# A change to a kernel

A Trainium2 kernel in raw Bass. Each change is traced through the code before it is run; then its result is given, and at the end why.

## The inputs

From the reference program:

~~~python
D_MODEL = 1024
BATCH = 1
SEQ = 128
DEPTH = 1
DEC_BATCH = 1
DEC_SEQ = 1024
PAST_LEN = 256
GRID_W = 64
D_MIX = D_MODEL
POOL_W = D_MIX // 2
POOL_WINDOWS = (2, 4, 8, 16)
N_POOL_GROUPS = 4
POOL_GROUP_DIM = POOL_W // N_POOL_GROUPS
MLSTM_W = D_MIX - POOL_W
MLSTM_HEADS = 4
MLSTM_HEAD_DIM = MLSTM_W // MLSTM_HEADS
QK_CONV_W = 3
CHUNK = 64
D_FF = 2816
N_GATE_COLS = 4 * MLSTM_HEADS
IN_COLS = POOL_W + 4 * MLSTM_W + N_GATE_COLS
ALPHA = (2.0 * DEPTH) ** 0.25
BETA = (8.0 * DEPTH) ** -0.25
LN_EPS = 1e-5
kernel_name = 'hybrid_pool_mlstm_diffusion_step'
_drawn_inputs = setup_inputs
def setup_inputs(seed: int = 0) -> dict:
    key = jax.random.key(seed)
    ks = jax.random.split(key, 26)
    f32 = jnp.float32
    def nrm(k, shape, s):
        return jax.random.normal(k, shape, f32) * s
    H, DH = MLSTM_HEADS, MLSTM_HEAD_DIM
    gate_base = jnp.array([0.0, 3.0, 0.0, 3.0], f32)[None, :, None]
    return {
        'x_prompt': nrm(ks[0], (BATCH, SEQ, D_MODEL), 1.0),
        'x_sample': nrm(ks[1], (DEC_BATCH, DEC_SEQ, D_MODEL), 1.0),
        'c': nrm(ks[2], (DEC_BATCH, D_MODEL), 1.0),
        'state_C': nrm(ks[3], (DEC_BATCH, DEPTH, 2, H, DH, DH), DH ** -0.5),
        'state_n': nrm(ks[4], (DEC_BATCH, DEPTH, 2, H, DH), 0.5),
        'state_m': nrm(ks[5], (DEC_BATCH, DEPTH, 2, H), 1.0),
        'c_ctx': nrm(ks[6], (D_MODEL,), 1.0),
        'w_ada': nrm(ks[7], (DEPTH, D_MODEL, 6 * D_MODEL), D_MODEL ** -0.5),
        'b_ada': nrm(ks[8], (DEPTH, 6 * D_MODEL), 0.02),
        'w_in': nrm(ks[9], (DEPTH, D_MODEL, IN_COLS), D_MODEL ** -0.5),
        'b_gates': (gate_base + nrm(ks[10], (DEPTH, 4, H), 0.5)).reshape(DEPTH, N_GATE_COLS),
        'w_qk_conv': nrm(ks[11], (DEPTH, QK_CONV_W, 2 * MLSTM_W), QK_CONV_W ** -0.5),
        'hn_g': 1.0 + nrm(ks[12], (DEPTH, MLSTM_W), 0.05),
        'w_pool': nrm(ks[13], (DEPTH, N_POOL_GROUPS, POOL_GROUP_DIM, POOL_GROUP_DIM), POOL_GROUP_DIM ** -0.5),
        'pool_scale': 1.0 + nrm(ks[14], (DEPTH, POOL_W), 0.05),
        'w_out': nrm(ks[15], (DEPTH, D_MIX, D_MODEL), BETA * D_MIX ** -0.5),
        'ln1_g': 1.0 + nrm(ks[16], (DEPTH, D_MODEL), 0.05),
        'ln1_b': nrm(ks[17], (DEPTH, D_MODEL), 0.02),
        'w_up': nrm(ks[18], (DEPTH, D_MODEL, 2 * D_FF), D_MODEL ** -0.5),
        'w_dw': nrm(ks[19], (DEPTH, 3, 3, D_FF), 1.0 / 3.0),
        'b_dw': nrm(ks[20], (DEPTH, D_FF), 0.02),
        'w_down': nrm(ks[21], (DEPTH, D_FF, D_MODEL), BETA * D_FF ** -0.5),
        'ln2_g': 1.0 + nrm(ks[22], (DEPTH, D_MODEL), 0.05),
        'ln2_b': nrm(ks[23], (DEPTH, D_MODEL), 0.02),
    }
def setup_inputs(seed=0):
    import zlib
    import numpy as np
    out = dict(_drawn_inputs(seed))
    spreads = {}
    factors = {'state_C': 8.0,
     'state_n': 8.0,
     'state_m': 8.0,
     'hn_g': 8.0,
     'pool_scale': 4.685,
     'ln1_b': 2.748,
     'b_dw': 8.0,
     'ln2_b': 2.913}
    for name, (base, spread) in spreads.items():
        noise = np.random.default_rng([zlib.crc32(name.encode()), seed]).standard_normal(out[name].shape)
        drawn = base * np.exp(spread * noise) if base else spread * noise
        out[name] = __import__('jax').numpy.asarray(drawn.astype(out[name].dtype))
    for name, factor in factors.items():
        out[name] = (out[name] * factor).astype(out[name].dtype)
    return out
~~~

## The kernel

This version passes the check below. Parts that the changes do not touch are left out, as marked.

~~~python
import concourse.bass as bass
from concourse import mybir
import numpy as np
from contextlib import ExitStack
F32 = mybir.dt.float32
F32R = mybir.dt.float32r
ALU = mybir.AluOpType
ACT = mybir.ActivationFunctionType
P = 128
DM = 1024
KT = DM // P
LAT, CTX = 1024, 128
T = LAT + CTX
# ... lines 14 to 22 left out
FT = FF // P
# ... lines 24 to 27 left out
UC = 512
RAWN = 4
# ... lines 30 to 34 left out
U_UP = U_OUT + KT * 2
N_PLAIN = 2
U_S = U_UP + 4 * N_PLAIN
N_PROD = 7
N_BODY = 4
U_DOWN = U_S + N_PROD * (FT - N_PLAIN)
BODIES = (FT - N_PLAIN) // N_BODY
assert BODIES * N_BODY == FT - N_PLAIN and U_UP % 4 == 0 and U_DOWN % 4 == 0
TH = T // 2
TC = TH // 2
U_END = U_DOWN + NG * FT * 2
GU = 2 * FT
DRING = 8
POOL_KT = 5
USRING = 4
# ... lines 50 to 52 left out
AB = AC // P
KH = KT // 2
ADA1_BLOCKS = (2, 0, 3, 1)
ROW_BLOCKS = (0, 1)
# ... lines 57 to 91 left out
def layer(nc, x_prompt, x_sample, c, state_C, state_n, state_m, c_ctx, w_ada, b_ada, w_in, b_gates,
          w_qk_conv, hn_g, w_pool, pool_scale, w_out, ln1_g, ln1_b, w_up, w_dw, b_dw, w_down,
          ln2_g, ln2_b, inv_count, y_prompt, y_sample, new_C, new_n, new_m, scan_rows, gate_rows, pool_out, x1_rows, u_rows):
    with ExitStack() as stack, nc.allow_non_contiguous_dma(reason="normaliser column of the state, stabiliser rows"):
# ... lines 96 to 104 left out
        raw = place("raw", [P, RAWN, UC])
# ... lines 106 to 216 left out
        wsum = place("wsum", [P, 4, UC])
# ... lines 218 to 227 left out
        raw3b = in_row("raw3b", 1, 2, [P, UC])
# ... lines 229 to 255 left out
        def xslot(n):
            slot = n % 4
            return (whi[:, slot, :], wlo[:, slot, :]) if slot < 2 else (xhi[:, slot - 2, :], xlo[:, slot - 2, :])
        def dslot(n):
            slot = (n - U_DOWN) % DRING
            return xslot(slot) if slot < 4 else (dhi[:, slot - 4, :], dlo[:, slot - 4, :])
        def uslot(kt):
            slot = kt % USRING
            return (us_row[slot][0][:, :], us_row[slot][1][:, :]) if slot < 2 else (ushi2[:, slot - 2, :], uslo2[:, slot - 2, :])
# ... lines 265 to 269 left out
        PRODUCTS = ((PA, [x[:, low, first] for x in H2], ("raw", 0)),
                    (PC, [x[:, 0, :, :] for x in (thi, tlo)], ("sum", 0)),
                    (PB, [x[:, 1, :, :] for x in (thi, tlo)], ("sum", 1)),
                    (PA, [x[:, high, first] for x in H2], ("raw", 1)),
                    (PB, [x[:, 2, :, :] for x in (thi, tlo)], ("sum", 2)),
                    (PC, [x[:, high, second] for x in H2], ("sum", 3)),
                    (PB, [x[:, 3, :, :] for x in (thi, tlo)], ("raw", 3)))
        def block_of(jj, n):
            kind, q = PRODUCTS[n][2]
            if kind == "sum":
                return wsum[:, q, :]
            return raw3b[:, :] if q == 3 and jj % 2 else raw[:, q, :]
# ... lines 282 to 284 left out
        raw_in = [sem(f"raw_in{b}") for b in range(RAWN)]
        whi_ready, wlo_dve, wlo_pool, pe_unit = sem("whi_ready"), sem("wlo_dve"), sem("wlo_pool"), sem("pe_unit")
# ... lines 287 to 336 left out
        (val_copied, wsum_ready), V_0 = pe_s, NT
# ... lines 338 to 372 left out
        def lo_ready(n):
            pool_up, dve_down = U_OUT + 1 - U_LO, U_LO + 2 * KT - 1
            if n < U_LO:
                return wlo_dve, n + 1
            if n < U_OUT:
                return wlo_pool, n - U_LO + 1
            if n == U_OUT + 1:
                return wlo_pool, pool_up
            if n < U_UP:
                return wlo_dve, U_LO + max(n - U_OUT, 1)
            if n < U_DOWN:
                return wlo_pool, pool_up + n - U_UP + 1
            return ((wlo_pool, pool_up + n - U_UP + 1) if n < U_DOWN + 2 * POOL_KT else
                    (wlo_dve, dve_down + n - U_DOWN - 2 * POOL_KT + 1))
# ... lines 387 to 392 left out
        def wait_lo(eng, n):
            eng.wait_ge(*lo_ready(n))
        def wait_raw_free(eng, n):
            if n >= RAWN:
                wait_lo(eng, n - RAWN)
        def s_unit(b, jj, n):
            return N_BODY * N_PROD * b + (U_S + N_PROD * jj + n)
        def s_lo(b, jj, n):
            return N_BODY * N_PROD * b + (lo_ready(U_S + N_PROD * jj + n)[1])
        def raw_done(r):
            return 16 * (U_S // RAWN + FT - N_PLAIN + r // RAWN + 1)
        def h_bank(ck):
            return 5 if ck < LT else 7
        def raw_wait(eng, n):
            eng.wait_ge(raw_in[n % RAWN], 16 * (n // RAWN + 1))
# ... lines 408 to 410 left out
        def _(sp):
            ada_v = w_ada[0].rearrange("(k p) n -> p k n", p=P)
            def load_ada1(i):
                if i >= ADA1_RING:
                    sp.wait_ge(acc1_ready, 1)
                blk, half = ADA1_BLOCKS[i // 2], i % 2
                sp.dma_start(adaw1[:, i % ADA1_RING, :, :], ada_v[:, half * KH:(half + 1) * KH, blk * AC:(blk + 1) * AC]
# ... lines 418 to 423 left out
            def load_proj(n):
                wait_raw_free(sp, n)
                tile, half = proj_unit(n)
                col = proj_col(tile)
                sp.dma_start(raw[:, n % RAWN, :].rearrange("p (k n) -> p k n", k=KH),
                             proj_v[:, half * KH:(half + 1) * KH, col:col + P]
                             ).then_inc(raw_in[n % RAWN], 16)
# ... lines 431 to 461 left out
            for n in range(2 * NPROJ):
                if n + RAWN < U_OUT:
                    load_proj(n + RAWN)
                while pairs < N_ADA2 * KT // 2 and 2 * (pairs - 1) <= (0, 0, 2, 4, ADA_FIRST)[min(n, 4)] + ada_done(n - 1) - ADA_FIRST:
                    blk, pair = 4 + pairs // 4, pairs % 4
                    if pairs >= 2:
                        sp.wait_ge(ada_used, pairs - 1)
                    sp.dma_start(adaw[:, pairs % 2, :, :], ada_v[:, 2 * pair:2 * pair + 2, blk * AC:(blk + 1) * AC]
# ... lines 470 to 502 left out
            def load_out(n):
# ... lines 504 to 506 left out
                sp.dma_start(raw[:, n % RAWN, :], w_out[0, k * P:(k + 1) * P, half * UC:(half + 1) * UC]
                             ).then_inc(raw_in[n % RAWN], 16)
            for s in range(NSTEP):
                if s + 1 < NSTEP:
                    scan_load(s + 1)
                n = 2 * NPROJ + s + RAWN
                if n < U_OUT:
                    load_proj(n)
                elif n < U_OUT + RAWN:
# ... lines 516 to 540 left out
            load_x(2)
            sp.wait_ge(pe_hT, NT)
            for row, vector in enumerate((ln1_g, ln1_b)):
                sp.dma_start(lnrows[:, row, :], vector[0].partition_broadcast(P)).then_inc(ln_in, 16)
            for n in range(U_OUT + 12, U_UP):
                load_out(n)
            sp.wait_ge(mixlo_ready, NG)
            load_x(3)
            up_v = w_up[0].rearrange("(k p) n -> p k n", p=P)
            def load_up(i, col):
                for q in range(4):
                    if i is None:
                        wait_raw_free(sp, U_UP + q)
                    else:
                        free, count = lo_ready(U_UP + q)
                        sp.wait_ge(free, 4 * i + (count - RAWN))
                    unit = up_v[:, (q % 2) * KT // 2:(q % 2 + 1) * KT // 2, bass.ds(col + (FF if q < 2 else 0), P)]
                    sp.dma_start(raw[:, q, :].rearrange("p (k n) -> p k n", k=KT // 2), unit).then_inc(raw_in[q], 16)
            def load_block(q, col, dst):
                unit = up_v[:, (q % 2) * KT // 2:(q % 2 + 1) * KT // 2, bass.ds(col + (FF if q < 2 else 0), P)]
                sp.dma_start(dst.rearrange("p (k n) -> p k n", k=KT // 2), unit).then_inc(raw_in[q], 16)
            load_up(None, 0)
            for t in range(NT):
                if t == NT - 1:
                    load_up(1, P)
                store_x1(t)
                if t + 4 < NT:
                    load_x(t + 4)
            for q in range(4):
                wait_lo(sp, U_UP + 4 + q)
                load_block(q, P * N_PLAIN, raw[:, q, :])
            def store_u(i, par, count):
                sp.wait_ge(u_ready, count)
                sp.dma_start(u_rows[bass.ds(P * i, P), :], ub[:, par, :]).then_inc(u_out[par], 16)
            def up_loads(b, jj, blk=None):
                col = N_BODY * P * b + P * (N_PLAIN + jj + 1)
                sp.wait_ge(wsum_ready, 4 * N_BODY * b + (V_0 + 4 * jj + 3))
                if jj == 0 and blk == 0:
                    sp.wait_ge(pe_unit, U_S)
                for q in (2, 0):
                    load_block(q, col, raw[:, q, :])
                load_block(3, col, raw[:, 3, :] if jj % 2 else raw3b[:, :])
                sp.wait_ge(wlo_pool, s_lo(b, jj, 3))
                load_block(1, col, raw[:, 1, :])
                if blk is not None:
                    m = N_BODY * b + jj
                    sp.wait_ge(ada3_used, N_BODY * b + (jj + 1))
                    sp.dma_start(adaw2[:, :], w_ada[0, bass.ds(P * m - blk * DM, P), 5 * DM + blk * AC:5 * DM + (blk + 1) * AC]
                                 ).then_inc(ada3_in, 16)
                store_u(N_BODY * b + (N_PLAIN + jj - 1), (jj + 1) % 2, N_BODY * b + (N_PLAIN + jj))
            store_u(0, 0, 1)
            for blk in range(N_ADA3):
                with sp.Fori(2 * blk, 2 * blk + 2) as b:
                    for jj in range(N_BODY):
                        up_loads(b, jj, blk)
            for jj in range(N_BODY - 1):
                up_loads(BODIES - 1, jj)
            def load_down(q, row, free, count):
                sp.wait_ge(free, count)
                sp.dma_start(raw[:, q, :], w_down[0, bass.ds(row, P), (q % 2) * UC:(q % 2 + 1) * UC]).then_inc(raw_in[q], 16)
            def load_u(g, kt, slot):
                sp.dma_start(ur[slot][:, :], u_rows[bass.ds(P * kt, P), grp(g)]).then_inc(ur_in[slot], 16)
            def load_kt(g, r):
                load_down(r % 4, r // 2 * P, *lo_ready(U_DOWN + g * GU + r - RAWN))
                if r % 2:
                    sp.wait_ge(*ulo_ready(g * FT + r // 2 - 2))
                    load_u(g, r // 2, r // 2 % 2)
            for q in (0, 2):
                load_down(q, q // 2 * P, wsum_ready, V_0 + 4 * (FT - N_PLAIN))
            load_down(3, P, wsum_ready, V_0 + 4 * (FT - N_PLAIN))
            load_down(1, 0, *lo_ready(U_DOWN - N_PROD + 3))
            for par in both:
                sp.wait_ge(u_out[par], UO_0 + 16)
            load_u(0, 0, 0)
            sp.wait_ge(pe_ada, N_ADA1 + N_ADA2 + 1)
            load_u(0, 1, 1)
            store_u(FT - 2, FT % 2, FT - 1)
            sp.wait_ge(growT_ready, 3)
            sp.dma_start(gate_rows, growT2[:, :]).then_inc(gate_out, 16)
            for b in range(4):
                sp.wait_ge(y_out[b], 16 * times(b))
            def load_z(t):
                sp.wait_ge(y_out[t % 4], 16 * (t // 4 + times(t % 4)))
                sp.dma_start(zt[:, t % 4, :], x1_rows[t]).then_inc(y_in[t % 4], 16)
            def store_y(t):
                sp.wait_ge(z_ready, t + 1)
                sp.dma_start(x_rows(y_sample, y_prompt, t), zt[:, t % 4, :]).then_inc(y_out[t % 4], 16)
            for g in range(NG):
                n0, kt0 = U_DOWN + g * GU, g * FT
                if g == 0:
                    for r in range(4, 16):
                        load_kt(g, r)
                    store_u(FT - 1, (FT - 1) % 2, FT)
                def pairs_of(begin, end):
                    with sp.Fori(begin, end) as pair:
                        for q in range(4):
                            free, count = lo_ready(n0 + 16 + q)
                            load_down(q, pair * (2 * P) + q // 2 * P, free, 4 * pair + (count - 16 - RAWN))
                            if q % 2:
                                free, count = ulo_ready(kt0 + 8 + q // 2)
                                sp.wait_ge(free, 2 * pair + (count - 8 - 2))
                                sp.dma_start(ur[q // 2][:, :], u_rows[bass.ds(pair * (2 * P) + q // 2 * P, P), grp(g)]
                                             ).then_inc(ur_in[q // 2], 16)
                if g:
                    for r in range(12):
# ... lines 646 to 683 left out
        def _(pe):
# ... lines 685 to 704 left out
            def ada1_cols(j):
# ... lines 706 to 708 left out
                for b in range(AB):
                    blk = ROW_BLOCKS[j] * AB + b
                    last = nc.tensor.transpose(ps[:, 7, 2 * blk:2 * blk + 2], arow[:, j % 2, b * P:(b + 1) * P],
                                               ident[0:2, 0:2])
                return last
            def acc_cols(bank, col, acc):
                for b in range(AB):
                    for w in both:
                        last = mm(ps[:, bank, col + 2 * b:col + 2 * b + 2], acc[w][:, b * P:(b + 1) * P], pick[:, w, :],
# ... lines 718 to 795 left out
            def gate_job(kind):
# ... lines 797 to 800 left out
                elif kind == "grow":
# ... lines 802 to 805 left out
                elif kind == "mcol":
                    pe.wait_ge(mrow_ready, 1)
                    mm(ps[:, 7, 0:1], mrow[0:1, :], one11[0:1, :], start=True, stop=True).then_inc(pe_mcol, 1)
                elif kind == "tok":
# ... lines 810 to 872 left out
            def k_transposes(s, d):
# ... lines 874 to 876 left out
                elif s >= 1:
# ... lines 878 to 883 left out
            def numerators(s, d):
                ck = scan_chunks(s)[d]
                pe.wait_ge(p_ready[d], s + 1)
                if s < LT:
# ... lines 888 to 893 left out
                    elif s >= 1:
# ... lines 895 to 1012 left out
            for i in range(2, NT):
# ... lines 1014 to 1017 left out
                for j in range(2 * KT):
# ... lines 1019 to 1023 left out
                    elif j == 2 * KT - 1:
# ... lines 1025 to 1052 left out
            def plain_tile():
                for q in range(4):
# ... lines 1055 to 1057 left out
                    if q == 2:
                        pe.wait_ge(val_copied, V_0 + 1)
# ... lines 1060 to 1066 left out
            def seven(b, jj, aux=None):
                j, done = N_BODY * b, jj + 1
                for n, (bank, (b_hi, b_lo), _) in enumerate(PRODUCTS):
                    pe.wait_ge(wlo_pool, s_lo(b, jj, n))
                    if n == 0:
                        pe.wait_ge(g_out, j + (N_PLAIN + jj))
                    elif n == 1:
                        pe.wait_ge(val_copied, V_0 + N_PLAIN)
                        pe.wait_ge(c12_added, j + (A_0 + jj))
                    elif n == 2:
                        pe.wait_ge(x1_copied, j + (X_0 + done))
                    elif n == 4:
                        pe.wait_ge(x2_copied, j + (X_0 + done))
                    elif n == 5:
                        pe.wait_ge(x5_copied, j + (C_0 + done))
                    elif n == 6:
                        pe.wait_ge(c22_added, j + (C_0 + done))
                    if n in (1, 2):
                        pe.wait_ge(tlo_pool, L_0 + n)
                    elif n in (4, 6):
                        pe.wait_ge(tlo_dve, L_0 + 2)
                    if aux is not None and n == 5:
                        aux()
                    hi_w, lo_w = xslot(N_PROD * jj + n)
                    for c_ in range(2):
                        for k in range(KH):
                            ks, cols = slice(k * P, (k + 1) * P), slice(c_ * TC, (c_ + 1) * TC)
                            out = ps[:, bank + c_, 0:TC]
                            mm(out, hi_w[:, ks], b_hi[:, k, cols], start=(n < 2 and k == 0), stop=False, skip_group_check=True)
                            mm(out, hi_w[:, ks], b_lo[:, k, cols], start=False, stop=False, skip_group_check=True)
                            last = mm(out, lo_w[:, ks], b_hi[:, k, cols], start=False, stop=(k == KH - 1),
                                      skip_group_check=True)
                    last.then_inc(pe_unit, 1)
            plain_tile()
            with pe.Fori(0, BODIES - 1) as b:
                for jj in range(N_BODY):
                    seven(b, jj)
            def ada3_cols():
                pe.wait_ge(g_out, FT - N_BODY + 1)
# ... lines 1106 to 1109 left out
            def gate_rows2():
                pe.wait_ge(g_out, FT - N_BODY + 3)
                nc.tensor.transpose(ps[0:2 * KT, 0, AUX:AUX + P], adaT[:, A_G2:A_G2 + KT, :].rearrange("p k w -> p (k w)"),
                                    ident[:, :]).then_inc(pe_grows, 1)
            for jj in range(N_BODY):
# ... lines 1115 to 1118 left out
                seven(BODIES - 1, jj, {0: ada3_cols, 2: gate_rows2}.get(jj))
# ... lines 1120 to 1127 left out
            for g in range(NG):
                n0, kt0 = U_DOWN + g * GU, g * FT
                if g == 0:
                    for i in range(GT):
                        pe.wait_ge(*((g_out, FT), (val_copied, V_0 + FT), (c12_added, A_0 + FT - N_PLAIN))[i])
                        for r in range(4):
                            if i == 0:
                                pe.wait_ge(*lo_ready(n0 + r))
# ... lines 1136 to 1140 left out
                else:
                    for r in range(4):
                        pe.wait_ge(*lo_ready(n0 + r))
                        if r % 2 == 0:
                            pe.wait_ge(*ulo_ready(kt0 + r // 2))
                        for i in range(GT):
                            if r < 2 and GT * g + i >= 4:
                                pe.wait_ge(down_used, GT * g + i - 3)
                            elif r < 2 and GT * g + i == 3:
# ... lines 1150 to 1152 left out
                def double(step):
                    for j in range(8):
                        r = 4 + j
                        ready, count = lo_ready(n0 + 12 + j)
# ... lines 1157 to 1163 left out
                if g == 0:
                    for j in range(8):
                        r = 4 + j
                        pe.wait_ge(*lo_ready(n0 + r))
# ... lines 1168 to 1174 left out
                for i in range(GT):
                    very_last = g == NG - 1 and i == GT - 1
                    rs = range(GU - 8, GU)
                    for r in sorted(rs, key=lambda r: r % 2) if very_last else rs:
                        if i == 0:
                            pe.wait_ge(*lo_ready(n0 + r))
# ... lines 1181 to 1185 left out
                        elif i == GT - 1 and not very_last:
# ... lines 1187 to 1190 left out
        def _(act):
            link = chain(act, act_chain)
            fn = nc.scalar.activation
            def hi(n):
# ... lines 1195 to 1197 left out
                fn(whi[:, n % 2, :], raw[:, n % RAWN, :], ACT.Copy).then_inc(whi_ready, 1)
# ... lines 1199 to 1283 left out
            for n in range(4, 2 * NPROJ):
# ... lines 1285 to 1296 left out
                if n % 2:
# ... lines 1298 to 1301 left out
                    elif tile < 2 * H:
# ... lines 1303 to 1360 left out
            def out_hi(j):
# ... lines 1362 to 1372 left out
                fn(oslot(j)[0], raw[:, j % RAWN, :], ACT.Copy).then_inc(whi_ready, 1)
# ... lines 1374 to 1448 left out
            for t in range(2, NT):
                if t == NT - 2:
                    for q in range(4):
                        raw_wait(act, U_UP + q)
                        act.wait_ge(pe_unit, U_OUT + q + 1)
                        fn(oslot(q)[0], raw[:, q, :], ACT.Copy).then_inc(whi_ready, 1)
# ... lines 1455 to 1471 left out
            def plain_hi(n, free):
                raw_wait(act, n)
                act.wait_ge(pe_unit, free)
                fn(whi[:, n % 2, :], raw[:, n % 4, :], ACT.Copy).then_inc(whi_ready, 1)
# ... lines 1476 to 1478 left out
            def s_hi(b, jj, n):
                kind, q = PRODUCTS[n][2]
                if kind == "sum":
                    act.wait_ge(wsum_ready, 4 * N_BODY * b + (V_0 + 4 * jj + q + 1))
                else:
                    act.wait_ge(raw_in[q], 16 * N_BODY * b + 16 * (U_S // RAWN + jj + 1))
                act.wait_ge(pe_unit, s_unit(b, jj, n) - 3)
                fn(xslot(N_PROD * jj + n)[0], block_of(jj, n), ACT.Copy).then_inc(whi_ready, 1)
            def formed(b, jj, n):
                act.wait_ge(pe_unit, s_unit(b, jj, n) + 1)
            def next_hi(b, jj, n):
                if jj < N_BODY - 1:
# ... lines 1491 to 1493 left out
            def down_hi(r, free=None):
                act.wait_ge(raw_in[r % 4], raw_done(r))
                act.wait_ge(pe_unit, U_DOWN + r - DRING + 1 if free is None else free)
                fn(dslot(U_DOWN + r)[0], raw[:, r % 4, :], ACT.Copy).then_inc(whi_ready, 1)
# ... lines 1498 to 1501 left out
            def seven(b, jj, end=False, aux=None):
                j, par = N_BODY * b, jj % 2
                formed(b, jj, 0)
                act.wait_ge(val_copied, j + (V_0 + N_PLAIN + jj))
                fn(ps[:, PB:PB + 2, 0:TC], ps[:, PA:PA + 2, 0:TC], ACT.Copy).then_inc(x1_copied, 1)
                s_hi(b, jj, 4)
                formed(b, jj, 1)
                act.wait_ge(u_ready, j + (N_PLAIN + jj - 1))
                fn(halves(val[:, par, second]), ps[:, PC:PC + 2, 0:TC], ACT.Copy).then_inc(x5_copied, 1)
                s_hi(b, jj, 5)
                formed(b, jj, 2)
                act.wait_ge(c12_added, j + (A_0 + jj))
                fn(halves(x2[:, :]), ps[:, PB:PB + 2, 0:TC], ACT.Copy).then_inc(x2_copied, 1)
                s_hi(b, jj, 6)
                formed(b, jj, 3)
                act.wait_ge(conv_ready, j + (N_PLAIN + jj - 1))
                fn(halves(gs[:, par, first]), ps[:, PA:PA + 2, 0:TC], ACT.Copy).then_inc(g_out, 1)
                if end:
                    us_hi(0, 0)
                    down_hi(0, U_DOWN - 3)
                else:
                    next_hi(b, jj, 0)
                gelu(j + (N_PLAIN + jj - 1))
                if end:
                    down_hi(1, U_DOWN - 2)
                    down_hi(2, U_DOWN - 1)
                    us_hi(0, 1)
                else:
                    next_hi(b, jj, 1)
                    next_hi(b, jj, 2)
                if aux is not None:
                    aux()
                act.wait_ge(c12_added, j + (A_0 + jj + 1))
                acc_init(j + (N_PLAIN + jj), par)
                formed(b, jj, 6)
                fn(halves(val[:, par, first]), ps[:, PB:PB + 2, 0:TC], ACT.Copy).then_inc(val_copied, 1)
                if end:
                    down_hi(3, U_DOWN)
                else:
                    next_hi(b, jj, 3)
# ... lines 1542 to 1556 left out
            act.wait_ge(pe_unit, U_S - 1)
            s_hi(0, 0, 0)
            gelu(0)
            act.wait_ge(pe_unit, U_S)
# ... lines 1561 to 1567 left out
            with act.Fori(0, BODIES - 1) as b:
                for jj in range(N_BODY):
                    seven(b, jj)
# ... lines 1571 to 1573 left out
            for jj in range(N_BODY):
                seven(BODIES - 1, jj, jj == N_BODY - 1, grow_evac if jj == 2 else None)
            for r in range(4, 8):
                down_hi(r, U_DOWN)
                if r % 2:
                    us_hi(0, r // 2)
            for g in range(NG):
                n0, kt0 = U_DOWN + g * GU, g * FT
# ... lines 1582 to 1587 left out
                with act.Fori(1 if g == 0 else 0, 5) as step:
                    for j in range(8):
                        r = 4 + j
                        act.wait_ge(raw_in[r % 4], 32 * step + raw_done(g * GU + r))
                        act.wait_ge(pe_unit, 8 * step + (n0 + r - DRING + 1))
                        fn(dslot(n0 + r)[0], raw[:, r % 4, :], ACT.Copy).then_inc(whi_ready, 1)
# ... lines 1594 to 1598 left out
        def _(pool):
# ... lines 1600 to 1604 left out
            def sub_hi(out, full, hi_part):
                return nc.gpsimd.tensor_tensor(out, full, hi_part.bitcast(F32), ALU.subtract)
# ... lines 1607 to 1617 left out
            for g, win in enumerate(WINDOWS):
# ... lines 1619 to 1673 left out
                link(tt(xl, res, xl, ALU.subtract))
                tt(xg[:, LAT:T], bctx[:, 8:8 + CTX], xg[:, LAT:T], ALU.subtract).then_inc(pool_y, 1)
# ... lines 1676 to 1681 left out
            def lo(n):
                pool.wait_ge(whi_ready, n + 1)
                sub_hi(wlo[:, n % 2, :], raw[:, n % RAWN, :], whi[:, n % 2, :]).then_inc(wlo_pool, 1)
# ... lines 1685 to 1723 left out
                    select(s + 1, 0)
                    select(s + 1, 1)
            pool.wait_ge(hvar_ready, fin + 1)
            pool.wait_ge(hn_ready, fin - 1)
            tt(rsh[:, fin % 2, :, :], mvh[:, fin % 2, :, 1:2], neghalf[:, :, :], ALU.pow).then_inc(hrstd_ready, 1)
            def mix_lo(n):
                g = GRP_ORDER[n]
                pool.wait_ge(mixhi_ready, n + 1)
                pool.wait_ge(mixlo_ready, n)
                sub_hi(mixlo[:, H:2 * H, grp(g)], qk[:, 0:H, grp(g)], mixhi[:, H:2 * H, grp(g)]).then_inc(mixlo_ready, 1)
            def rstd_ln(j):
                pool.wait_ge(var_ready, NT + j + 1)
                tt(rstd[:, j % 4, :], mv[:, j % 4, 1:2], neghalf[:, 0, :], ALU.pow).then_inc(rstd_ready, 1)
            def lo_up(q):
                pool.wait_ge(whi_ready, U_UP + q + 1)
                hi_w, lo_w = oslot(q)
                sub_hi(lo_w, raw[:, q, :], hi_w).then_inc(wlo_pool, 1)
            mix_lo(1)
            mix_lo(2)
            for j in range(6):
                rstd_ln(j)
            for t in range(3, NT):
                if t == NT - 2:
                    lo_up(0)
                    lo_up(1)
                if t == NT - 1:
                    lo_up(2)
                    lo_up(3)
                pool.wait_ge(tb_ready, t - 2)
                rstd_ln(2 * t)
                pool.wait_ge(tb_ready, t - 1)
                rstd_ln(2 * t + 1)
            pool.wait_ge(tb_ready, NT)
            def t_lo(q):
                pool.wait_ge(thi_ready, T_0 + T_ORDER.index(q) + 1)
# ... lines 1759 to 1798 stand in the diff
                hi_w, lo_w = dslot(n)
                sub_hi(lo_w, raw[:, m, :], hi_w).then_inc(wlo_pool, 1)
            def us_lo(kt):
                pool.wait_ge(ushi_ready, kt + 1)
                hi_u, lo_u = uslot(kt)
                sub_hi(lo_u, ur[kt % 2][:, :], hi_u).then_inc(uslo_first, 1)
            lo(U_UP + 4)
            lo(U_UP + 5)
            t_lo(0)
            lo(U_UP + 6)
            lo(U_UP + 7)
            t_lo(1)
            ahead(0, 0)
            with pool.Fori(0, BODIES - 1) as b:
                for jj in range(N_BODY):
                    for n in range(4, N_PROD):
                        s_low(b, jj, n)
                    if jj < N_BODY - 1:
                        ahead(b, jj + 1)
                    else:
                        ahead(b + 1, 0)
            for jj in range(N_BODY):
                for n in range(4, N_PROD):
                    s_low(BODIES - 1, jj, n)
                if jj < N_BODY - 1:
                    ahead(BODIES - 1, jj + 1)
            for kt in range(POOL_KT):
                for r in (2 * kt, 2 * kt + 1):
                    down_lo(U_DOWN + r, r % 4)
                us_lo(kt)
            for t in range(NT):
                rstd_ln(2 * NT + t)
        @block.vector
        def _(dve):
            link = chain(dve, dve_chain)
            v = nc.vector
# ... lines 1835 to 1841 left out
            def norm_stats(buf, slot, count, ready, load, load_count):
                dve.wait_ge(load, load_count)
                for b in range(2):
                    ins = v.bn_stats(stats[:, slot, 6 * b:6 * b + 6], buf[:, b * 512:(b + 1) * 512])
                link(ins)
                link(v.bn_aggr(mv[:, slot, :], stats[:, slot, :]))
                tsc(mv[:, slot, 1:2], mv[:, slot, 1:2], EPS, None, ALU.add).then_inc(ready, 1)
            def normalise(out, buf, slot, ready, count):
                dve.wait_ge(ready, count)
                return tsc(out, buf, mv[:, slot, 0:1], rstd[:, slot, :], ALU.subtract, ALU.mult)
# ... lines 1852 to 1873 left out
            def lo(n):
                dve.wait_ge(whi_ready, n + 1)
                tt(wlo[:, n % 2, :], raw[:, n % RAWN, :], whi[:, n % 2, :].bitcast(F32), ALU.subtract).then_inc(wlo_dve, 1)
            def h1_lo(k):
                dve.wait_ge(h1hi_ready, k + 1)
                tt(h1lo[:, k, :], xT[:, k, :], h1hi[:, k, :].bitcast(F32), ALU.subtract).then_inc(h1lo_ready, 1)
# ... lines 1880 to 1941 left out
            def gate_chain2():
                dve.wait_ge(ln_ready, 1)
                link(stt(lf[:, :], fr[:, :], 0.0, Wr[:, :], ALU.min, ALU.subtract))
# ... lines 1945 to 1947 left out
                link(tt(Ac[:, :], li[:, :], Bc[:, :], ALU.subtract))
# ... lines 1949 to 1973 left out
            def gate_chain4():
# ... lines 1975 to 1979 left out
                tt(gcol[:, 4:5], gcol[:, 6:7], gcol[:, 3:4], ALU.subtract)
                link(tt(gcol[:, 5:6], gcol[:, 0:1], gcol[:, 3:4], ALU.subtract))
                tt(enm[:, :], nM[:, :], Bc[:, :], ALU.subtract).then_inc(exps_in, 1)
# ... lines 1983 to 2008 left out
            def ada_unit(u):
                blk, kk = divmod(u, KT)
# ... lines 2011 to 2013 left out
                if kk == 0:
                    dve.wait_ge(pe_ada, N_ADA1 + blk)
# ... lines 2016 to 2122 left out
            def out_lo(j):
# ... lines 2124 to 2127 left out
                tt(lo_w, raw[:, j % RAWN, :], hi_w.bitcast(F32), ALU.subtract).then_inc(wlo_dve, 1)
            def mix_lo(n):
                g = GRP_ORDER[n]
                dve.wait_ge(mixhi_ready, n + 1)
                tt(mixlo[:, H:2 * H, grp(g)], qk[:, 0:H, grp(g)], mixhi[:, H:2 * H, grp(g)].bitcast(F32), ALU.subtract
# ... lines 2133 to 2175 left out
            def ln_stats(buf):
                slot = nst[0] % 4
                for b in range(2):
                    ins = v.bn_stats(stats[:, slot, 6 * b:6 * b + 6], buf[:, b * 512:(b + 1) * 512])
                link(ins)
                link(v.bn_aggr(mv[:, slot, :], stats[:, slot, :]))
                tsc(mv[:, slot, 1:2], mv[:, slot, 1:2], EPS, None, ALU.add).then_inc(var_ready, 1)
# ... lines 2183 to 2197 left out
            def norm1(t, ready=None):
# ... lines 2199 to 2201 left out
                link(stt(y, y, mv[:, j % 4, 0:1], lnrows[:, 0, :], ALU.subtract, ALU.mult))
# ... lines 2203 to 2207 left out
            def h2_lo(t):
                tok_ = chunk(TOK_ORDER[t])
                dve.wait_ge(h2hi_ready, t + 1)
                tt(h2lo[:, :, tok_], h2f[:, :, tok_], h2hi[:, :, tok_].bitcast(F32), ALU.subtract).then_inc(h2lo_ready, 1)
# ... lines 2212 to 2242 left out
            def t_sum(q):
                out = tf[:, q, :, :]
                if q == 0:
                    link(tt(out, h2f_hi[:, low, second], h2f_hi[:, low, first], ALU.subtract))
                    link(tt(out, out, h2f_lo[:, low, second], ALU.add))
                    last = tt(out, out, h2f_lo[:, low, first], ALU.subtract)
                elif q == 1:
                    dve.wait_ge(t_ready, T_0 + 1)
                    link(tt(out, h2f_hi[:, high, second], tf[:, 0, :, :], ALU.subtract))
                    last = tt(out, out, h2f_lo[:, high, second], ALU.add)
                elif q == 2:
                    link(tt(out, h2f_hi[:, high, second], h2f_hi[:, low, second], ALU.subtract))
                    link(tt(out, out, h2f_lo[:, high, second], ALU.add))
                    last = tt(out, out, h2f_lo[:, low, second], ALU.subtract)
                else:
                    dve.wait_ge(t_ready, T_0 + 2)
                    link(tt(out, h2f_hi[:, high, first], tf[:, 1, :, :], ALU.subtract))
# ... lines 2260 to 2268 left out
                    dve.wait_ge(conv_step, N_STEP * i + m)
                g3 = gs[:, par, 0:LAT].rearrange("p (r w) -> p r w", w=GRID_W)
                a3 = acc_lat.rearrange("p (r w) -> p r w", w=GRID_W)
                g_ctx = gs[:, par, LAT:T]
                dve.wait_ge(acc_begun, i + (A_0 + 1))
                for m, (dy, dx) in enumerate(others):
                    tap = 3 * (dy + 1) + dx + 1
                    (ro, ri), (co, ci) = shifted(GRID_H, dy), shifted(GRID_W, dx)
                    step(stt(a3[:, ro, co], g3[:, ri, ci], taps[:, tap:tap + 1], a3[:, ro, co], ALU.mult, ALU.add), 2 + m)
                for dx in (-1, 1):
                    co, ci = shifted(CTX, dx)
                    ins = stt(acc_ctx[:, co], g_ctx[:, ci], taps[:, 4 + dx:5 + dx], acc_ctx[:, co], ALU.mult, ALU.add)
                    if dx < 0:
                        step(ins, N_STEP)
                    else:
                        ins.then_inc(conv_ready, 1)
            def load_taps(i):
                v.tensor_copy(taps[:, 0:NTAP], dwc[:, :].rearrange("p (t f) -> p t f", f=FT)[:, :, bass.ds(i, 1)])
                v.tensor_copy(taps[:, NTAP:NTAP + 1], colv[:, bass.ds(i + V_BDW, 1)]).then_inc(conv_step, 1)
            def u_make(i, par, stored):
                dve.wait_ge(gelu_ready, i + 1)
                dve.wait_ge(val_copied, i + (V_0 + 1))
                if stored is not None:
                    dve.wait_ge(u_out[par], stored)
                tt(ub[:, par, LAT:T], acc_ctx[:, :], val[:, par, LAT:T], ALU.mult)
                tt(ub[:, par, 0:LAT], acc_lat, val[:, par, 0:LAT], ALU.mult).then_inc(u_ready, 1)
            def ada3(b, jj, blk):
                m = N_BODY * b
                dve.wait_ge(ada3_in, 16 * m + 16 * (jj + 1))
                dve.wait_ge(ada3_used, m + (jj + 1))
                v.tensor_copy(cpair[:, 0:1], colv[:, bass.ds(m + (V_C + jj - blk * KT), 1)])
                v.tensor_copy(cpair[:, 1:2], colv[:, bass.ds(m + (V_CC + jj - blk * KT), 1)]).then_inc(ada3_step, 1)
                dve.wait_ge(ada3_step, m + (jj + 1))
                for w in both:
                    out = aacc2[blk][w][:, :]
                    last = stt(out, adaw2[:, :], cpair[:, w:w + 1], out, ALU.mult, ALU.add)
# ... lines 2305 to 2322 stand in the diff
            load_taps(0)
            dve.wait_ge(h2lo_ready, NT)
# ... lines 2325 to 2331 stand in the diff
            for q in (3, 2):
                dve.wait_ge(thi_ready, T_0 + T_ORDER.index(q) + 1)
                tt(tlo[:, q, :, :], tf[:, q, :, :], thi[:, q, :, :].bitcast(F32), ALU.subtract).then_inc(tlo_dve, 1)
            dve.wait_ge(pe_unit, U_S)
            for blk in range(N_ADA3):
                for w in both:
                    last = v.memset(aacc2[blk][w][:, :], 0.0)
            last.then_inc(ada3_used, 1)
            for blk in range(N_ADA3):
                with dve.Fori(2 * blk, 2 * blk + 2) as b:
# ... lines 2342 to 2348 stand in the diff
                       bc(colv[:, V_BADA + A_G2:V_BADA + 6 * KT].unsqueeze(2), [P, KT, 2]), ALU.add).then_inc(ada_b, 1)
            conv(FT - 1, (FT - 1) % 2)
            def res2(t, halves=1):
                bank, wide = down_bank(t // GT, 2 * (t % GT)), DM // halves
                dve.wait_ge(y_in[t % 4], 16 * (t // 4 + 1 + times(t % 4)))
                for half in range(halves):
                    g, i = t // GT, t % GT
                    if i < GT - 1:
                        dve.wait_ge(pe_zt, N_ZT + (GT - 1) * g + i + 1)
                    elif g < NG - 1:
                        dve.wait_ge(pe_unit, U_DOWN + (g + 1) * GU)
                    else:
                        dve.wait_ge(pe_zt, N_ZT + (GT - 1) * NG + half + 1)
                    cols = slice(half * wide, (half + 1) * wide)
                    src = ps[:, bank + half:bank + half + 2 // halves, :].rearrange("p a n -> p (a n)")
                    tt(zb[:, cols], src, grows2[:, who(t), cols], ALU.mult).then_inc(down_used, 1)
                    dve.wait_ge(down_used, t + 1 + half)
                    link(stt(zt[:, t % 4, cols], zt[:, t % 4, cols], ALPHA, zb[:, cols], ALU.mult, ALU.add))
                    if halves == 2:
                        ins = v.bn_stats(stats[:, t % 4, 6 * half:6 * half + 6], zt[:, t % 4, cols])
                        if half:
                            link(ins)
            def stats3(t):
                ln_stats(zt[:, t % 4, :])
            def gain3(t, halves=1):
                slot, wide = (2 * NT + t) % 4, DM // halves
                dve.wait_ge(rstd_ready, 3 * NT + t + 1)
                for half in range(halves):
                    z = zt[:, t % 4, half * wide:(half + 1) * wide]
                    cols = slice(half * wide, (half + 1) * wide)
                    link(stt(z, z, mv[:, slot, 0:1], lnrows2[:, 0, cols], ALU.subtract, ALU.mult))
                    stt(z, z, rstd[:, slot, :], lnrows2[:, 1, cols], ALU.mult, ALU.add).then_inc(z_ready, 1)
            def down_lo(n, m, count):
                dve.wait_ge(whi_ready, count)
                hi_w, lo_w = dslot(n)
                tt(lo_w, raw[:, m, :], hi_w.bitcast(F32), ALU.subtract).then_inc(wlo_dve, 1)
            def us_lo(slot, src, count):
                dve.wait_ge(ushi_ready, count)
                hi_u, lo_u = uslot(slot)
                tt(lo_u, src, hi_u.bitcast(F32), ALU.subtract).then_inc(uslo_ready, 1)
# ... lines 2389 to 2391 left out
            def lo_pair(g, kt):
                for r in (2 * kt, 2 * kt + 1):
                    n = U_DOWN + g * GU + r
# ... lines 2395 to 2397 left out
            for g in range(NG):
# ... lines 2399 to 2421 left out
                with dve.Fori(1, 5) as step:
                    for j in range(8):
                        r = 4 + j
                        n, kt = U_DOWN + g * GU + r, g * FT + r // 2
# ... lines 2426 to 2448 left out
def kernel(**inputs):
# ... lines 2450 to 2452 left out
    arrays, args = {}, []
    for name in _INS + ["inv_count"]:
        a = inverse_counts() if name == "inv_count" else np.ascontiguousarray(inputs[name])
        arrays[f"in_{name}"] = a
        args.append(nc.dram_tensor(f"in_{name}", a.shape, F32, kind="ExternalInput").ap())
    for i, shape in enumerate(_OUTS):
        args.append(nc.dram_tensor(f"out_{i}", shape, F32, kind="ExternalOutput").ap())
    args.append(nc.dram_tensor("scan_rows", (2, P, P), F32).ap())
    args.append(nc.dram_tensor("gate_rows", (2 * KT, P), F32).ap())
    args.append(nc.dram_tensor("pool_out", (2, P, H, T), F32).ap())
    args.append(nc.dram_tensor("x1_rows", (NT, P, DM), F32).ap())
    args.append(nc.dram_tensor("u_rows", (FT * P, T), F32).ap())
    layer(nc, *args)
    r = _run(nc, [arrays], core_ids=[0])
    return tuple(r.results[0][f"out_{i}"] for i in range(len(_OUTS)))
~~~

## The check

Each version is built for the chip and then run in the instruction-level simulator with its race detector on. The run must end, and the outputs must be finite and agree with the reference within bounds. A version can fail by a data race, a semaphore race, a deadlock, NaN or inf, wrong values, a read of memory that it has not written, or a refusal by the build. The simulator fills memory that was never written with NaN and refuses most reads of bytes that still belong to an earlier tile.

## Change 1, to the kernel above

~~~diff
--- before.py
+++ after.py
@@ -1759,40 +1759,12 @@
                 if q < 2:
                     pool.wait_ge(t_ready, T_0 + q + 2)
                 sub_hi(tlo[:, q, :, :], tf[:, q, :, :], thi[:, q, :, :]).then_inc(tlo_pool, 1)
-            def s_sum(b, jj, q):
-                def landed(slot):
-                    pool.wait_ge(raw_in[slot], 16 * N_BODY * b + 16 * (U_S // RAWN + jj + 1))
-                def formed(n):
-                    pool.wait_ge(wsum_ready, 4 * N_BODY * b + (V_0 + 4 * jj + n))
-                def raw_lo_done(n):
-                    pool.wait_ge(wlo_pool, s_lo(b, jj, n) - N_PROD)
-                a22 = raw3b[:, :] if jj % 2 else raw[:, 3, :]
-                if q == 0:
-                    landed(2)
-                    landed(3)
-                    raw_lo_done(1)
-                    args = (raw[:, 2, :], a22, ALU.add)
-                elif q == 1:
-                    landed(0)
-                    raw_lo_done(2)
-                    formed(1)
-                    args = (wsum[:, 0, :], raw[:, 0, :], ALU.subtract)
-                elif q == 2:
-                    raw_lo_done(4)
-                    args = (raw[:, 0, :], raw[:, 2, :], ALU.subtract)
-                else:
-                    landed(1)
-                    raw_lo_done(5)
-                    formed(2)
-                    args = (raw[:, 1, :], wsum[:, 1, :], ALU.subtract)
-                tt(wsum[:, q, :], *args).then_inc(wsum_ready, 1)
             def s_low(b, jj, n):
                 pool.wait_ge(whi_ready, s_unit(b, jj, n) + 1)
                 hi_w, lo_w = xslot(N_PROD * jj + n)
                 sub_hi(lo_w, block_of(jj, n), hi_w).then_inc(wlo_pool, 1)
             def ahead(b, jj):
                 for n in range(4):
-                    s_sum(b, jj, n)
                     s_low(b, jj, n)
             def down_lo(n, m):
                 pool.wait_ge(whi_ready, n + 1)
@@ -2305,18 +2277,56 @@
                 last.then_inc(ada3_used, 1)
             def two(x):
                 return x.rearrange("p (c n) -> p c n", c=2)
-            def seven(b, jj, blk=None):
+            def s_sum(b, jj, q):
+                def landed(slot):
+                    dve.wait_ge(raw_in[slot], 16 * N_BODY * b + 16 * (U_S // RAWN + jj + 1))
+                def formed(n):
+                    dve.wait_ge(wsum_ready, 4 * N_BODY * b + (V_0 + 4 * jj + n))
+                def raw_lo_done(n):
+                    dve.wait_ge(wlo_pool, s_lo(b, jj, n) - N_PROD)
+                a22 = raw3b[:, :] if jj % 2 else raw[:, 3, :]
+                if q == 0:
+                    landed(2)
+                    landed(3)
+                    raw_lo_done(1)
+                    args = (raw[:, 2, :], a22, ALU.add)
+                elif q == 1:
+                    landed(0)
+                    raw_lo_done(2)
+                    formed(1)
+                    args = (wsum[:, 0, :], raw[:, 0, :], ALU.subtract)
+                elif q == 2:
+                    raw_lo_done(4)
+                    args = (raw[:, 0, :], raw[:, 2, :], ALU.subtract)
+                else:
+                    landed(1)
+                    raw_lo_done(5)
+                    formed(2)
+                    args = (raw[:, 1, :], wsum[:, 1, :], ALU.subtract)
+                tt(wsum[:, q, :], *args).then_inc(wsum_ready, 1)
+            def next_sum(b, jj, q):
+                if jj < N_BODY - 1:
+                    s_sum(b, jj + 1, q)
+                else:
+                    s_sum(b + 1, 0, q)
+            def seven(b, jj, blk=None, more=True):
                 j, par = N_BODY * b, jj % 2
                 i = j + (N_PLAIN + jj)
                 conv(j + (N_PLAIN + jj - 1), 1 - par)
                 if blk is not None:
                     ada3(b, jj, blk)
+                if more:
+                    next_sum(b, jj, 0)
+                    next_sum(b, jj, 1)
                 dve.wait_ge(pe_unit, s_unit(b, jj, 4) + 1)
                 dve.wait_ge(x5_copied, j + (C_0 + jj + 1))
                 c22 = two(val[:, par, second])
                 tt(c22, c22, ps[:, PB:PB + 2, 0:TC], ALU.add).then_inc(c22_added, 1)
                 u_make(j + (N_PLAIN + jj - 1), 1 - par, 8 * j + (UO_0 + 16 * ((N_PLAIN + jj - 1) // 2)))
                 load_taps(i)
+                if more:
+                    next_sum(b, jj, 2)
+                    next_sum(b, jj, 3)
                 dve.wait_ge(pe_unit, s_unit(b, jj, 5) + 1)
                 dve.wait_ge(x2_copied, j + (X_0 + jj + 1))
                 tt(two(gs[:, par, second]), two(x2[:, :]), ps[:, PC:PC + 2, 0:TC], ALU.add).then_inc(c12_added, 1)
@@ -2325,7 +2335,10 @@
             t_sum(0)
             t_sum(1)
             t_sum(3)
+            for q in range(3):
+                s_sum(0, 0, q)
             conv(0, 0)
+            s_sum(0, 0, 3)
             t_sum(2)
             u_make(0, 0, None)
             load_taps(1)
@@ -2342,7 +2355,7 @@
                     for jj in range(N_BODY):
                         seven(b, jj, blk)
             for jj in range(N_BODY):
-                seven(BODIES - 1, jj)
+                seven(BODIES - 1, jj, None, jj < N_BODY - 1)
                 if jj == 0:
                     dve.wait_ge(pe_ada, N_ADA1 + N_ADA2 + 1)
                     tt(adaT[:, A_G2:6 * KT, :], ps[:, 0, AUX:AUX + 2 * KT].rearrange("p (b w) -> p b w", w=2),
~~~

### Trace

1. The hunks, in order.
- Hunk 1 (Pool): `s_sum` is deleted with its waits on `raw_in`, `wsum_ready`, `wlo_pool`; `ahead` keeps only `s_low` for n = 0..3.
- Hunk 2 (DVE): `s_sum` and `next_sum` are added; they read `raw`, `raw3b`, `wsum`, write `wsum[:, q, :]`, increment `wsum_ready`. `seven` forms sums 0, 1 of the next tile after `ada3` and sums 2, 3 after `load_taps`.
- Hunk 3: sums 0..2 of tile (0,0) before `conv(0, 0)`, sum 3 after it.
- Hunk 4: the last tile passes `more=False`.

2. Constants and counts. `FF` is left out; with D_FF = 2816, FT = 22, BODIES = 5, tiles m = 4b + jj = 0..19. Let W0 = U_S // RAWN and L(m, n) = `s_lo` = lo_ready(U_S)[1] + 7m + n. `next_sum(b, 3, q)` calls `s_sum(b + 1, 0, q)`, tile m+1. Sums: 4 in the prologue, 4 in each of `seven` m = 0..18, total 80 = `4 * (FT - N_PLAIN)`, which `load_down` waits for. The order q = 0, 1, 2, 3 per tile is unchanged, so every `wsum_ready` count keeps its meaning. Operands are fp32 SBUF tiles, legal on VectorE; no space is added.

3. Writes of `wsum` against the previous tile's readers. PRODUCTS reads sums 0, 1, 2, 3 at n = 1, 2, 4, 5. `raw_lo_done(1/2/4/5)` waits L(m-1, n), the Pool `s_low` of exactly that product. That `s_low` waited `whi_ready >= s_unit + 1`, so ACT's copy has finished too. The same-engine reads of `wsum[:, 0]` and `wsum[:, 1]` are covered by `formed(1)`, `formed(2)`. Pool's `s_low` of a sum waits `whi_ready`, whose ACT copy waited `wsum_ready`, so its read follows the DVE write.

4. Can sums 0, 1 of tile m+1 block inside `seven(m)`? They need loads 2, 3, 0 of tile m+1. `up_loads(m)` issues these after `wsum_ready >= V_0 + 4m + 3` (sum 2 of tile m, formed in `seven(m-1)` or the prologue) and after `store_u` of `up_loads(m-1)`, which waits `u_ready >= m + 1`. `u_make` in `seven(m-1)` makes index m, count m + 1; for m = 0 the prologue's `u_make(0, 0, None)` gives 1. Of DVE's work, L(m, 1), L(m, 2) need only what comes earlier. Nothing here depends on later DVE work.

5. Sums 2, 3 in `seven(m)`. L(m, 4) needs ACT `s_hi(m, 4)`, sum 2 of tile m: done. L(m, 5) needs `s_hi(m, 5)`, behind `u_ready >= j + N_PLAIN + jj - 1` = m + 1: done a tile earlier. `landed(1)` needs SP past L(m, 3), issued before its `ada3_used` wait. DVE's `c12_added` comes after sum 3; ACT waits `A_0 + jj + 1` only after `s_hi(m, 6)`, and Pool's L(m, 5) precedes all that. No cycle is formed. In the prologue `landed` needs L of the plain units `U_UP + 4 + q`; Pool runs `t_lo(0)` between them, needing `t_ready` from `t_sum(0)`, `t_sum(1)`, issued before the sums. ACT's part of that stretch (lines 1542 to 1556) is left out.

6. What did the removed Pool `s_sum` order for SP? `up_loads(m)` overwrites `raw[:, 2]`, `raw[:, 0]` and one slot-3 buffer after a single wait, `sp.wait_ge(wsum_ready, ... V_0 + 4 * jj + 3)`. `raw[:, 0, :]` of tile m has three readers: sums 1 and 2, and product n = 0, `("raw", 0)`, read by ACT `s_hi(m, 0)` and Pool `s_low(m, 0)`. In the old `ahead`, Pool issued `s_sum 0, s_low 0, s_sum 1, s_low 1, s_sum 2`, so the increment SP waits for came after `s_low(m, 0)` on Pool, itself behind `whi_ready` from ACT. In the new code sum 2 of tile m waits only `raw_lo_done(4)` = L(m-1, 4).

7. Tile m = 1 by hand. Sum 2 of tile 1 is issued in `seven(0)` after `pe_unit >= s_unit(0, 0, 4) + 1`, `x5_copied`, `c22_added`, `u_make(1)` and `load_taps`. It brings `wsum_ready` to V_0 + 7, which `up_loads(0, 1)` waits for. SP must first finish `up_loads(0, 0)`: L(0, 3), `ada3_used >= 1`, `u_ready >= 2`, all met by `u_make(1)`. Then `load_block(0, col, raw[:, 0, :])` brings tile 2's weights. Does DVE know that tile 1's `raw[:, 0]` was consumed? `u_make(1)` waits `gelu_ready >= 2`. ACT's `seven(0)` issues `next_hi(b, jj, 0)` just before `gelu(1)`; the bodies of `next_hi` and `gelu` are partly left out, so ACT's read may be covered this way. Pool's `s_low(1, 0)` is another matter: it increments only `wlo_pool`, to L(1, 0). DVE has waited at most for L(0, 4), SP at most for L(0, 3), and PE progress seen by DVE is product 4 of tile 0, that is L(0, 4). `val_copied >= V_0 + 2` is the plain tile. ACT's waits before `gelu(1)` reach `pe_unit` for product 3 of tile 0 and `s_unit(1, 0) - 3`, product 3 again. No chain runs from L(1, 0) to the DMA write of `raw[:, 0, :]`.

8. Tile m = 0, met earlier. Sum 2 is in the prologue, V_0 + 3. `up_loads(0, 0, 0)` adds `sp.wait_ge(pe_unit, U_S)`, the end of the plain tile, which does not involve `s_low(0, 0)`. Before it stands `store_u(0, 0, 1)`: `u_ready >= 1`, `gelu_ready >= 1`, with `s_hi(0, 0, 0)` ahead of `gelu(0)` on ACT. Pool's `s_low(0, 0)` follows `t_lo(1)` and yields L(0, 0). DVE's highest `wlo_pool` wait by then is `raw_lo_done(5)` = L(0, 0) + 5 - 7 = L(0, 0) - 2. SP's was `U_UP + 7` = U_S - 1, L(0, 0) - 1. The overwrite of `raw[:, 0, :]` with tile 1 is unordered with Pool's read, on the first trip.

9. The slot-3 buffer. Tile m's copy is read at n = 6, `("raw", 3)`, by `s_low(m, 6)`, and overwritten for tile m+2 in `up_loads(m+1)` after sum 2 of tile m+1. In the old Pool loop `s_low(m, 4..6)` preceded `ahead(m+1)`. Now sum 2 of tile m+1 waits L(m, 4) only; for m = 0, `raw[:, 3]` is reloaded by `up_loads(0, 1)` with L(0, 6) unwaited. A second unordered pair, one tile later.

10. Remaining places. `raw[:, 1]` is read by `s_low(m, 3)` and sum 3 of tile m; SP waits only L(m, 3). Sum 3 comes first? L(m, 3) follows ACT's `next_hi(.., 3)`, after `c12_added >= A_0 + jj + 1`, issued on DVE after sum 3; for tile 0 the ACT lines are left out. `raw[:, 2]` is read only by sums 0 and 2. The last tile: `load_down(0)` waits V_0 + 80, from `seven(18)`, while `s_low(19, 0)` still reads `raw[:, 0]`, and `load_down(3)` writes `raw[:, 3]`, read by `s_low(18, 6)`: the same gap again.

11. Weighing. Counts agree, no cycle appears in the printed lines, the build has nothing to refuse. The ordering that Pool's stream gave between `s_low` reads and the `wsum_ready` count SP waits for is gone, and no wait replaces it. First met is the DMA into `raw[:, 0, :]` in `up_loads(0, 0, 0)` against Pool's `s_low(0, 0, 0)`; the slot-3 and `load_down` pairs follow. The missing order holds on every schedule, whereas wrong values depend on timing, so the race detector is expected to report a data race.

Verdict before the run: it fails with a data race (chance of passing: 5 in 100).

### Result

The version failed with a data race.

~~~text
RaceCondition: Single-core race (core 0)
WRITE(raw_49) without proper synchronization with prior op READ(raw_49) which is Pool instruction #190, but this WRITE is only synchronized with Pool instructions through #188. The current op is SDMA packets on HWDGE queue of SP (qSPDynamicHW) engines 0,1,2,3,4,5,6,7,8,9,10,11,12,13,14,15 (#205 on engine 0).
Prior Instruction I-9594 :  PL TensorTensor wait:S[whi_ready]>=65 out=[dt.float32r@wlo_51_set:[[1024, 128], [1, 512]]] in=[dt.float32@raw_49_set:[[2048, 128], [1, 512]], dt.float32@whi_50_set:[[1024, 128], [1, 512]]] op=AluOpType.subtract  update:S[wlo_pool]++1
Current Instruction I-575 :  SP DMACopy out=[dt.float32@raw_49_set:[[2048, 128], [128, 4], [1, 128]], R64[SP_bcreg0_lo:SP_bcreg0_hi]] in=[dt.float32@in_w_up_set:R[SP_tmp_573][[5632, 128], [720896, 4], [1, 128]], R64[SP_bcreg0_lo:SP_bcreg0_hi]] queue=qSPDynamicHW mode=Copy oob_is_err=True cce_op=AluOpType.bypass single_packet=False ant_dge_precooked=True  update:S[raw_in0]+=16
~~~

## Trying a fix

Step 8 found it: Pool #190 (`whi_ready` >= 65, U_S = 64) is `s_low(0, 0, 0)`; I-575 is the SP load of `raw[:, 0, :]`, ordered only through #188. Waiting for L(m, 0) before these loads also covers L(m-1, 6), the slot-3 reader; `load_down` needs the same.

~~~diff
--- before.py
+++ after.py
@@ -576,4 +576,5 @@
                 col = N_BODY * P * b + P * (N_PLAIN + jj + 1)
                 sp.wait_ge(wsum_ready, 4 * N_BODY * b + (V_0 + 4 * jj + 3))
+                sp.wait_ge(wlo_pool, s_lo(b, jj, 0))
                 if jj == 0 and blk == 0:
                     sp.wait_ge(pe_unit, U_S)
@@ -606,4 +607,5 @@
                     sp.wait_ge(*ulo_ready(g * FT + r // 2 - 2))
                     load_u(g, r // 2, r // 2 % 2)
+            sp.wait_ge(*lo_ready(U_DOWN - N_PROD))
             for q in (0, 2):
                 load_down(q, q // 2 * P, wsum_ready, V_0 + 4 * (FT - N_PLAIN))
~~~

L(m, 0) orders the ACT and Pool reads of `raw[:, 0, :]`, and, one count earlier, the old slot-3 buffer, before SP overwrites them. `lo_ready(U_DOWN - N_PROD)` does so for the down weights. Both counts are reached from tile m's product 0, whose ACT copy precedes the `acc_init` that `conv` in `seven(m)` needs, so no cycle appears. The remaining risk lies in left-out lines, chiefly the ACT prologue, and in a hidden later race. Chance of passing: 88 in 100.

The patched version passed the check.

The run confirms that the two added waits together satisfy the check; it was not run on a chip. Neither hunk was tested alone, so the slot-3 and `load_down` parts are not proven separately. The patch cures the fault and keeps the sums on DVE. It also holds back the load of `raw[:, 2, :]`, which only sums 0 and 2 read and which therefore does not need the new wait. The forecast's `acc_init` link rests on a left-out body. No further place shows.

## Why change 1 failed

A reload by SP needs a wait chain from every read of the buffer by ACT, Pool or DVE; the rule comes from the code. Before the change, Pool's `ahead` issued `s_low(b, jj, 0)` ahead of sum 2, so the `wsum_ready` count covered that read. On DVE, sum 2 waits only `s_lo(b, jj, 4) - N_PROD`, three below the needed count.

The Trainium skill, Trainium Architecture — The Big Picture, says engines synchronize only through semaphores. On a chip, a late Pool could read the next tile's weights and form a wrong `wlo` (not run).

The trace in hindsight. The trace's verdict was right. Steps 6 and 8 decided it, and both hold. Step 8's value L(0, 0) - 2 holds: it is reached at sum 3, which precedes `u_make(0, 0, None)`, whose `u_ready` count SP waits for in `store_u(0, 0, 1)`. Steps 5, 7 and 10 rested in part on left-out ACT lines; the message names Pool's read, not ACT's. The second faults of steps 9 and 10, slot 3 and `load_down`, were not reported. The patched version orders them as well with its two added waits.

To carry over. When work that increments a semaphore moves to another engine, list every waiter on that semaphore and every read that the old engine's program order placed before the increment. Each buffer reload behind such a wait must still be ordered after those reads, by a chain of waits that remains or by a new wait.
